# A change to a kernel

A Trainium2 kernel in Tile for eight cores. Each change is traced through the code before it is run; then its result is given, and at the end why.

## The inputs

From the reference program:

~~~python
D_MODEL = 1024
BATCH = 1
SEQ = 256
DEPTH = 2
MIX_WIDTH = D_MODEL
ATT_WIDTH = MIX_WIDTH // 2
FOURIER_WIDTH = MIX_WIDTH - ATT_WIDTH
N_HEADS = 8
HEAD_DIM = ATT_WIDTH // (2 * N_HEADS)
V_HEAD_DIM = 2 * HEAD_DIM
N_FGROUPS = 4
FGROUP_DIM = FOURIER_WIDTH // N_FGROUPS
IN_COLS = 3 * ATT_WIDTH + FOURIER_WIDTH
D_FF = ((8 * D_MODEL + 3 * 256 - 1) // (3 * 256)) * 256
Q_BLOCK = 128
LN_EPS = 1e-5
SUBLN_EPS = 1e-5
ALPHA = (2.0 * DEPTH) ** 0.25
BETA = (8.0 * DEPTH) ** -0.25
LAMBDA_STD = 0.1
DEPTH_2 = 1
N_ATTN_HEADS = 8
HEAD_DIM_2 = 64
ATTN_WIDTH = N_ATTN_HEADS * HEAD_DIM_2
N_CONV_GROUPS = 8
CONV_GROUP_DIM = 64
CONV_WIDTH = N_CONV_GROUPS * CONV_GROUP_DIM
CONV_KSIZE = 3
D_FF_2 = 2816
N_SUBLAYERS = 3
N_MOD = 3
EPS = 1e-6
FFN_RES_WEIGHT = 0.5
MIX_IN_WIDTH = 3 * CONV_WIDTH + 3 * ATTN_WIDTH + 2 * D_MODEL
_drawn_inputs = setup_float32
def setup_float32(seed=0):
    out = dict(first_inputs(seed))
    for name, value in second_inputs(seed + 1).items():
        if name != "x":
            out[name + "_2"] = value
    return out
def setup_float32(seed=0):
    import zlib
    import numpy as np
    out = dict(_drawn_inputs(seed))
    spreads = {}
    factors = {'ln_in_g': 4.515,
     'ln_in_b': 3.253,
     'lam_params': 4.548,
     'subln_g': 8.0,
     'b_f': 8.0,
     'ln1_g': 3.511,
     'ln1_b': 3.409,
     'ln2_g': 3.604,
     'ln2_b': 3.498,
     'norm1_g_2': 8.0,
     'norm2_g_2': 7.262,
     'b_merge_2': 8.0,
     'norm3_g_2': 64.0,
     'final_g_2': 7.961,
     'w_attn_out_2': 3.144}
    for name, (base, spread) in spreads.items():
        noise = np.random.default_rng([zlib.crc32(name.encode()), seed]).standard_normal(out[name].shape)
        drawn = base * np.exp(spread * noise) if base else spread * noise
        out[name] = __import__('jax').numpy.asarray(drawn.astype(out[name].dtype))
    for name, factor in factors.items():
        out[name] = (out[name] * factor).astype(out[name].dtype)
    return out
def setup_inputs():
    return {k: jnp.asarray(v).astype(jnp.bfloat16) for k, v in setup_float32(0).items()}
~~~

## The kernel

This version passes the check below. Parts that the changes do not touch are left out, as marked.

~~~python
import math
import numpy as np
import ml_dtypes
import concourse.bass as bass
from concourse import mybir
BF = mybir.dt.bfloat16
HF = mybir.dt.float16
F32 = mybir.dt.float32
I32 = mybir.dt.int32
ALU = mybir.AluOpType
ACT = mybir.ActivationFunctionType
AX = ("core_a", "core_b", "hbm")
ALPHA = 4.0 ** 0.25
NG = 2
N = 16
TG = 128
# ... lines 17 to 37 left out
def kernel(tc, ins, outs):
    nc = tc.nc
    out = outs[0]
    V, S, T, SY, GP = nc.vector, nc.scalar, nc.tensor, nc.sync, nc.gpsimd
# ... lines 42 to 54 left out
    for tb in range(2):
# ... lines 56 to 65 left out
    with tc.sbuf_pool(name="w", bufs=1) as wp, tc.sbuf_pool(name="a", bufs=2) as ap, tc.sbuf_pool(name="a1", bufs=1) as a1, \
            tc.psum_pool(name="ps", bufs=1) as pp:
        def wt(shape, name, dt=BF):
            return wp.tile(shape, dt, name=name)
        def ps_mm(shape, dt=F32):
            return pp.tile(shape, dt, tag="mm", bufs=4, name="psmm")
        def ps_y(shape, dt=F32):
# ... lines 73 to 80 left out
        S.dma_start(out=cb16[:], in_=cbm_d[:])
# ... lines 82 to 85 left out
        cm = wt([128, 9, 128], "cm", HF)
        S.dma_start(out=cm[:], in_=cmat_d[:])
        ident, i32, i16, i64, iahi, ialo = (cm[:, k] for k in range(6))
        C128, S128, maskneg = cm[:, 6], cm[:, 7], cm[:, 8]
        eps5 = wt([128, 1], "eps5", F32)
        eps6 = wt([128, 1], "eps6", F32)
# ... lines 92 to 109 left out
        win, wo, wg, wu, wd = {}, {}, {}, {}, {}
# ... lines 111 to 156 left out
        wf = wt([128, 2, 64], "wf")
# ... lines 158 to 218 left out
        def pump1(after=None):
# ... lines 220 to 225 left out
        def pump(us, after=None):
            while us > 0 and state["i"] < len(loads):
                us -= pump1(after)
        def pump_to(n, after=None):
# ... lines 230 to 233 left out
        def pv(c0):
            return P[:, c0:c0 + 8]
        def bc(a):
            return a.unsqueeze(2).to_broadcast([128, 8, N])
        def bcn(a):
            return a.unsqueeze(1).to_broadcast([128, 8, N])
# ... lines 240 to 249 left out
        with tc.collective(replica_groups=GROUPS, shared_outs=shared, sems=45) as cc, \
                tc.manual_schedule(engines={E.PE, E.Activation, E.DVE, E.Pool, E.SP}):
            semi = iter(cc.sems)
            def gather(dst, src, pat):
                s = next(semi)
                inc = cc.remote_dma_broadcast_einops(dst, src, remote_sem=s, repeat=pat)
                cc.wait_inc(s, inc, acquire=[dst])
            def ag_x(i, j, xb):
                gather(Xb[i][:, :, j, :], xb.rearrange("p c n -> p (c n)"), "R p f -> S p R f")
# ... lines 259 to 262 left out
            def rs(i, j, part):
                s = next(semi)
# ... lines 265 to 267 left out
            def warm(n):
                ps = ps_mm([128, 512])
                for _ in range(n):
                    T.matmul(ps[:], lhsT=wz[:, 0:128], rhs=wz[:], start=True, stop=True)
            def sumres(res):
                ps = ps_s([128, 8, N])
# ... lines 274 to 279 left out
            def sumr(i, j, st, ps=None):
                fresh = ps is None
                if fresh:
                    ps = ps_s([128, 8, N])
                o = ps[:].rearrange("p c n -> p (c n)")
                for r in range(8):
                    T.matmul(o, lhsT=st, rhs=Rb[i][j][:, r, :], start=(r == 0 and fresh), stop=(r == 7),
                             skip_group_check=True)
                return ps[:]
            def new_h():
                return ap.tile([128, 8, N], F32, name="h", bufs=6)
            def new_xb():
                return ap.tile([128, 8, N], HF, name="xb", bufs=6)
            def new_t():
# ... lines 294 to 301 stand in the diff
                return [st[:, k, :] for k in range(len(srcs))]
            def square(y):
                yb = ap.tile([128, 8, N], BF, name="yb1")
                S.activation(yb[:], y, ACT.Square)
                return yb
            def rinv(st, eps, k=0):
                n, w = st.shape
                r = ap.tile([n, w], F32, name="ln_r", bufs=4)
                S.activation(r[:], st, ACT.Ln, bias=eps[0:n, :])
                bias = {"bias": lnr[k][0:n, :]} if k else {}
                return r, S.activation(r[:], r[:], ACT.Exp, scale=-0.5, **bias)
            H = [None, None]
            def gpt(o, a, b, op):
                return GP.tensor_tensor(o, a, b, op)
            def split_h(j, t):
                hi, lo = new_xb(), new_xb()
                GP.tensor_copy(hi[:], t[:])
                gpt(lo[:], t[:], hi[:], ALU.subtract)
                H[j] = (hi[:], lo[:])
            def ln_first(ys, g, b, pumpB):
                ymr = []
                for j in range(NG):
                    y = ys[j]
                    yb2 = ap.tile([128, 2, 8, N], BF, name="yb2")
                    S.copy(yb2[:, 0], y)
                    S.activation(yb2[:, 1], y, ACT.Square)
                    stm, stq = mean8(yb2[:, 0])[0], mean8(yb2[:, 1])[0]
                    if j == 0:
                        warm(3)
                    m2 = ap.tile([128, N], F32, name="ln_m2")
                    S.activation(m2[:], stm, ACT.Square)
                    m = ap.tile([128, N], F32, name="ln_m")
                    S.copy(m[:], stm)
                    var = ap.tile([128, N], F32, name="ln_var")
                    V.scalar_tensor_tensor(var[:], stq, 1e-5, m2[:], ALU.add, ALU.subtract)
                    r = ap.tile([128, N], F32, name="ln_r", bufs=4)
                    S.activation(r[:], var[:], ACT.Ln)
                    S.activation(r[:], r[:], ACT.Exp, scale=-0.5)
                    t, xb = new_t(), new_xb()
                    tt(t[:], y, bcn(m[:]), ALU.subtract)
                    tt(t[:], t[:], bc(g), ALU.mult)
                    tt(t[:], t[:], bcn(r[:]), ALU.mult)
                    last = tt(xb[:], t[:], bc(b), ALU.add)
                    ag_x(0, j, xb[:])
                    if j == 1:
                        pump(pumpB, last)
                    ymr.append((t, xb))
# ... lines 349 to 351 left out
                for j in range(NG):
                    t, xb = ymr[j]
                    mh, = mean8(xb[:])
                    tt(t[:], t[:], bcn(mh), ALU.subtract)
                    gpt(t[:], t[:], bc(b), ALU.add)
                    split_h(j, t)
# ... lines 358 to 377 stand in the diff
                    if j == 1:
                        pump(pumpB, last)
                    tt(t[:], t[:], bcn(mg), ALU.subtract)
                    def post():
                        gpt(t[:], t[:], bcn(r[:]), ALU.mult)
                        gpt(t[:], t[:], bc(bcen), ALU.add)
                        split_h(j, t)
                    posts.append(post)
                posts = []
                def finish():
# ... lines 388 to 405 stand in the diff
                for c in range(8):
                    T.transpose(xt[j][:, c, :], xo[j][:, c * 128:(c + 1) * 128], cb16[0:16, 0, 0:16])
            P0 = wt([128, 16], "P0", F32)
            pt = ps_mm([128, 128], BF)
# ... lines 410 to 423 stand in the diff
                for l in range(2):
                    V.tensor_tensor(lp[:, l], lamr[:, l, 0::2], lamr[:, l, 1::2], ALU.mult)
                ls = wt([128, 4], "ls", F32)
                V.reduce_sum(ls[:], lp[:].rearrange("p l a d -> p (l a) d"), axis=mybir.AxisListType.X)
                S.activation(le[:], ls[:], ACT.Exp)
            def prep_lam2():
                for l in range(2):
                    li = 0.8 - 0.6 * math.exp(-0.3 * l)
                    V.scalar_tensor_tensor(neglam[l][:], le[:, 2 * l + 1:2 * l + 2], -li, le[:, 2 * l:2 * l + 1], ALU.add, ALU.subtract)
            PM = wt([128, 4], "PM", F32)
            def prep_pm():
                pt = ps_mm([128, 4], BF)
# ... lines 436 to 440 left out
            P16 = wt([128, 128], "P16", HF)
            P5 = wt([128, 48], "P5", F32)
            bcen = wt([128, 48], "bcen", F32)
            def prep_p():
                pt = ps_mm([128, 128], BF)
# ... lines 446 to 448 left out
                V.tensor_scalar(P5[:], P[:, 16:64], 2.0 ** -5, None, ALU.mult)
            def prep_p2():
                pm = ps_mm([128, 48])
                T.matmul(pm[:], lhsT=ones, rhs=P16[:, 32:80], start=True, stop=True)
                bm = wt([128, 6], "bm", F32)
                V.reduce_sum(bm[:], pm[:].rearrange("p (a c) -> p a c", c=8), axis=mybir.AxisListType.X)
                V.tensor_tensor(bcen[:].rearrange("p (a c) -> p a c", c=8), P[:, 32:80].rearrange("p (a c) -> p a c", c=8),
                                bm[:].unsqueeze(2).to_broadcast([128, 6, 8]), ALU.subtract)
# ... lines 457 to 460 left out
            def csum(key, w):
                n = w.shape[0]
                cacc[key] = wt([n, 1], f"cacc{len(cacc)}", F32)
                center_sum(w, cacc[key][:])
            def csub(key, w, eng):
                acc, b = cacc[key][:], w.bitcast(BF)
                if eng is S:
                    S.mul(acc, acc, -1.0 / 1024)
                    S.activation(w, b, ACT.Identity, bias=acc)
                elif eng is GP:
                    GP.tensor_scalar(acc, acc, 1.0 / 1024, None, ALU.mult)
                    GP.tensor_tensor(w, b, acc.to_broadcast([w.shape[0], 1024]), ALU.subtract)
                else:
                    V.tensor_scalar(acc, acc, 1.0 / 1024, None, ALU.mult)
                    V.tensor_scalar(w, b, acc, None, ALU.subtract)
            NB = 64
            def bias_mm(pb, cols, v):
                for k, (get, n) in cols:
                    for c in range(8):
                        T.matmul(pb[0:n, k, :], lhsT=get(c), rhs=v[:, c:c + 1].to_broadcast([128, NB]), start=(c == 0), stop=(c == 7))
            Bf = {}
            def ffn_bias(l, v, half):
                w = (wg, wu)[half][l]
                pb = ps_mm([128, 3, NB])
                bias_mm(pb, [(m, (lambda c, m0=m0, mf=mf: w[c // 2][:, c % 2, m0:m0 + mf], mf)) for m, (m0, mf) in enumerate(MF)], v)
                B = ap.tile([128, 3], F32, name=f"Bf{half}")
                V.tensor_copy(B[:, 0:2], pb[:, 0:2, 0])
                V.tensor_copy(B[0:96, 2:3], pb[0:96, 2:3, 0])
                Bf[l, half] = B
            def nat(a, j):
                return a.rearrange("p (s j n) -> p s j n", s=8, j=2)[:, :, j, :]
            def proj1(ps, w, X, ncol, j):
                for c in range(8):
                    m = T.matmul(nat(ps, j), lhsT=w[:, c, 0:ncol], rhs=X[:, :, j, c * N:(c + 1) * N],
                                 start=(c == 0), stop=(c == 7))
                return m
            BANKS = ((0, 4), (4, 6), (6, 8))
            def part_mm(srcs, ws, allocs):
                ys = [al([128, c1 - c0, TG]) for al, (c0, c1) in zip(allocs, BANKS)]
                last = len(srcs) - 1
                for y, (c0, c1) in zip(ys, BANKS):
                    for m in range(len(srcs)):
                        for c in range(c0, c1):
                            T.matmul(y[:, c - c0, :], lhsT=ws[m][:, c * 128:(c + 1) * 128], rhs=srcs[m],
                                     start=(m == 0 and c == c0), stop=(m == last), skip_group_check=True)
                return ys
            def part_send(i, j, ys):
                part = ap.tile([128, 8, 8, N], HF, name="part", tag="part", bufs=2)
                for y, (c0, c1), cp in zip(ys, BANKS, (S.copy, V.tensor_copy, S.copy)):
                    last = cp(part[:, :, c0:c1, :], y[:].rearrange("p c (s n) -> p s c n", s=8))
                rs(i, j, part[:].rearrange("p s c n -> p s (c n)"))
                if j == 1:
                    pump(GAP.get(i, 0.0), last)
                return last
            GAP = {0: 1.4, 2: 1.4, 5: 1.4}
            YA, YB = (ps_y, ps_y, ps_s), (ps_mm, ps_mm, ps_mm)
# ... lines 517 to 523 stand in the diff
                            T.matmul(ps[0:mf, m, :].rearrange("p (s n) -> p s n", s=8), lhsT=w[c // 2][:, c % 2, m0:m0 + mf],
                                     rhs=X[:, :, j, c * N:(c + 1) * N], start=(c == 0), stop=(c == 7))
                def scale_r(t, ps, j, ms, k):
                    n = ms.stop - ms.start
                    V.tensor_tensor(t[0:k, ms], ps[0:k, ms], rows(i, j)[0:k].unsqueeze(1).to_broadcast([k, n, TG]), ALU.mult)
                def silu1(g, j):
                    t = ap.tile([128, 3, TG], F32, name="tg")
                    gc = ap.tile([128, 3, TG], F32, name="gc")
                    for ms, k in MS:
                        scale_r(t, g, j, ms, k)
                        for m in range(ms.start, ms.stop):
                            V.tensor_scalar(gc[0:k, m], t[0:k, m], bg[0:k, m:m + 1], -40.0, ALU.add, ALU.max)
                    for ms, k in MS:
                        S.activation(gc[0:k, ms], gc[0:k, ms], ACT.Exp, scale=-1.0)
                    for ms, k in MS:
                        S.activation(gc[0:k, ms], gc[0:k, ms], ACT.Ln, bias=one1[0:k, :])
                    for ms, k in MS:
                        S.activation(gc[0:k, ms], gc[0:k, ms], ACT.Exp, scale=-1.0, bias=lns[0:k, :])
                    return gc, t
                def silu2(gct):
                    gc, t = gct
                    for ms, k in MS:
                        n = ms.stop - ms.start
                        gpt(t[0:k, ms], t[0:k, ms], bg[0:k, ms].unsqueeze(2).to_broadcast([k, n, TG]), ALU.add)
# ... lines 548 to 553 stand in the diff
                        scale_r(t, u, j, ms, k)
                        for m in range(ms.start, ms.stop):
# ... lines 556 to 562 stand in the diff
                if fin:
# ... lines 564 to 577 stand in the diff
                    csub(("o", 1), wo[1][:], GP)
                aB = glu(cB, uB, 1)
                ysA = part_mm(aA, wdl, YA)
                part_send(i, 0, ysA)
                ysB = part_mm(aB, wdl, YB)
                part_send(i, 1, ysB)
            bt = wt([128, 80], "bt", F32)
            ca = wt([128, 8], "ca", HF)
            mo = wt([128, 9], "mo", F32)
# ... lines 587 to 589 left out
            sh16 = wt([128, 3, 8], "sh16", HF)
            gG = [wt([128, 8], f"gG{k}", F32) for k in range(3)]
            Gs = [wt([128, 8], f"Gs{k}", F32) for k in range(3)]
            def ada_in():
                pt = ps_mm([128, 128], BF)
                T.transpose(pt[:, 0:72], brow[0:72, :], cb16[0:72, 0, 0:72])
                T.transpose(pt[:, 72:80], crow[0:8, :], cb16[0:8, 0, 0:8])
                V.tensor_copy(bt[:], pt[:, 0:80])
                ct = wt([128, 8], "ct", F32)
                V.tensor_scalar(ct[:], bt[:, 72:80], -40.0, None, ALU.max)
                S.activation(ct[:], ct[:], ACT.Exp, scale=-1.0)
                V.tensor_scalar(ct[:], ct[:], 1.0, None, ALU.add)
                V.reciprocal(ct[:], ct[:])
                V.tensor_tensor(ca[:], ct[:], bt[:, 72:80], ALU.mult)
            def ada_mm(ms):
                pm = ps_mm([128, len(ms), NB])
                for k, m in enumerate(ms):
# ... lines 607 to 613 stand in the diff
                for k in range(3):
                    V.scalar_tensor_tensor(Gm[k][:], mod[:, 3 * k + 1], 1.0, pv(80 + 8 * k), ALU.add, ALU.mult)
                for k in range(3):
                    V.tensor_scalar(Gs[k][:], Gm[k + 1][:] if k < 2 else pv(104), 2.0 ** -8, None, ALU.mult)
                    V.tensor_tensor(gG[k][:], gatem[k], Gs[k][:], ALU.mult)
            Bm1 = wt([128, 3], "Bm1", F32)
            def mix_bias(k0, k1):
                pb = ps_mm([128, 3, NB])
# ... lines 622 to 632 stand in the diff
                pss = [[ps_y([128, 256]) for _ in range(2)], [ps_s([128, 256]) for _ in range(2)]]
                pqv, pk, pu = ps_mm([128, 256]), ps_mm([64, 256]), ps_mm([128, 256])
                qT = a1.tile([64, 256], HF, name="qT")
                kT = a1.tile([64, 256], HF, name="kT")
                vT = a1.tile([128, 256], HF, name="vT")
                uT = a1.tile([128, 256], HF, name="uT")
                tk, tq, tu = (a1.tile([n, 256], F32, name=f"t{k}") for k, n in (("k", 64), ("q", 128), ("u", 128)))
# ... lines 640 to 652 stand in the diff
                        scaled(tk, pk, j)
                        S.activation(nat(kT[:], j), nat(tk[:], j), ACT.Identity, bias=Bm[0:64, 0:1])
                        scaled(tq, pqv, j)
                        V.tensor_scalar(nat(qT[:], j), nat(tq[0:64], j), Bm[0:64, 1:2], qscale, ALU.add, ALU.mult)
                        if j == 0:
                            scaled(tu, pu, j)
                for qb in range(2):
                    for cp in range(2):
                        T.matmul(pss[qb][cp][:], lhsT=ident, rhs=sd[:, qb, :], start=True, stop=False,
                                 skip_group_check=True)
                if l == 0:
                    proj1(pu[:], wuu, X, 128, 0)
                    S.mul(qT[:], pqv[0:64, :], qscale)
# ... lines 666 to 673 stand in the diff
                                 rhs=kT[32 * cp:32 * cp + 32, :], start=False, stop=True, skip_group_check=True)
                proj1(pu[:], wuu, X, 128, 1)
                mx = a1.tile([128, 4], F32, name="mx")
                sm = a1.tile([128, 4], F32, name="sm")
                e = a1.tile([128, 2, 2, 256], HF, name="e", tag="u1")
                D = a1.tile([128, 4, 128], HF, name="D", tag="u2")
                rr = a1.tile([128, 4], F32, name="rr")
                for qb in range(2):
                    for cp in range(2):
                        ix = qb * 2 + cp
                        V.tensor_reduce(out=mx[:, ix:ix + 1], in_=pss[qb][cp][:], axis=mybir.AxisListType.X, op=ALU.min)
                        S.activation(e[:, qb, cp, :], pss[qb][cp][:], ACT.Exp, bias=mx[:, ix:ix + 1], scale=-1.0,
# ... lines 686 to 704 stand in the diff
                        for cp in range(2):
                            T.matmul(pas[qb][:, kb, :], lhsT=e[:, qb, cp, kb * 128:(kb + 1) * 128],
                                     rhs=D[:, 2 * qb + cp, :], start=(cp == 0), stop=(cp == 1))
                def dscale(eng, k):
                    if k % 2:
                        V.tensor_scalar(D[:, k, :], ident, rr[:, k:k + 1], neglam[l][:], ALU.mult, ALU.mult)
                    elif eng is V:
                        V.tensor_scalar(D[:, k, :], ident, rr[:, k:k + 1], None, ALU.mult)
                    else:
                        S.mul(D[:, k, :], ident, rr[:, k:k + 1])
                V.reciprocal(rr[:, 0:2], sm[:, 0:2])
# ... lines 716 to 728 stand in the diff
                V.tensor_copy(v[:], pvt[:])
# ... lines 730 to 738 stand in the diff
                qs = [slice(0, 128), slice(128, 256)]
                pos = [ps_mm([64, 128]) for _ in range(2)]
                for qb in range(2):
                    for kb in range(2):
                        T.matmul(pos[qb][:], lhsT=v[:, kb, :], rhs=aT[:, qb, kb, :], start=(kb == 0), stop=(kb == 1))
                    S.activation(osq[:, qs[qb]], pos[qb][:], ACT.Square)
                psts = [ps_s([64, 128]) for _ in range(2)]
                pf2 = ps_y([128, 256])
                k = 0
                for ab in range(2):
                    for tb in range(2):
                        T.matmul(pf2[64:128, :], lhsT=uab[:, tb, ab * 64:(ab + 1) * 64], rhs=cs[:, 2 * ab + tb, :],
                                 start=(k == 0), stop=(k == 3))
                        k += 1
                for qb in range(2):
                    T.matmul(psts[qb][:], lhsT=cb16[0:64, 1, 0:64], rhs=osq[:, qs[qb]], start=True, stop=True)
                    S.activation(orr[:, qs[qb]], psts[qb][:], ACT.Ln, scale=16.0, bias=eps5[0:64, :])
# ... lines 756 to 761 stand in the diff
                S.activation(af[64:128, :], pf2[64:128, :], ACT.Identity, bias=PM[64:128, l:l + 1])
# ... lines 763 to 788 stand in the diff
            def ln_rms_hop(i):
                res = [sumres(h) for h in H]
# ... lines 791 to 830 stand in the diff
                if fill0:
                    fill0()
                hs = [None, None]
                def head(j):
                    ps = sumr(i, j, st)
                    t, xb, h = new_t(), new_xb(), new_h()
                    tt(t[:], ps, bc(gG[k - 1][:]), ALU.mult)
                    tt(xb[:], t[:], HG[j][:], ALU.add)
                    ag_x(i + 1, j, xb[:])
                    t = new_t()
# ... lines 841 to 848 stand in the diff
                    h = H[j]
                    def post():
                        HG[j] = new_h()
                        gpt(HG[j][:], h, bc(Gs[k][:]), ALU.mult)
                    posts.append(post)
                posts = []
                def finish():
# ... lines 856 to 870 stand in the diff
            def mixer_bias(ks):
                pb = ps_mm([128, 5, NB])
                ws = (wmC, wmB, wmA, wmGa, wmGb)
                bias_mm(pb, [(k, (lambda c, w=ws[k]: w[:, c, :], 128)) for k in ks], sh16[:, 1])
                if ks[0] == 0:
                    V.tensor_copy(Bm2[:, 0:3], pb[:, 0:3, 0])
                else:
                    V.tensor_tensor(Bm2[:, 3:5], pb[:, 3:5, 0], P[:, 112:114], ALU.add)
            fin = rms_hop(4, i16, 1, 6.5, True, None, lambda: mixer_bias((0, 1, 2)))
            X = Xb[5]
            pz = [ps_y([128, 128]), ps_y([128, 256])]
            T.matmul(pz[0][:], lhsT=ident, rhs=maskneg, start=True, stop=False, skip_group_check=True)
            T.matmul(pz[1][:, 128:256], lhsT=ident, rhs=maskneg, start=True, stop=False, skip_group_check=True)
            pqv, pkc, pcc = ps_mm([128, 256]), ps_mm([128, 256]), ps_mm([128, 256])
            tk, tq, tc_ = (a1.tile([128, 256], F32, name=f"t{k}") for k in ("k2", "q", "u"))
            qT = a1.tile([64, 256], HF, name="qT")
            kT = a1.tile([64, 256], HF, name="kT")
            for j in range(NG):
                proj1(pkc[:], wmC, X, 128, j)
                proj1(pqv[:], wmB, X, 128, j)
                if j == 0:
                    fin()
                proj1(pcc[:], wmA, X, 128, j)
                for t, ps in ((tk, pkc), (tq, pqv), (tc_, pcc)):
# ... lines 895 to 897 left out
                    elif t is tq:
                        V.tensor_scalar(nat(qT[:], j), nat(tq[0:64], j), Bm2[0:64, 1:2], 0.125, ALU.add, ALU.mult)
            mixer_bias((3, 4))
            vT = a1.tile([128, 256], HF, name="vT")
            T.matmul(pz[1][:], lhsT=qT[:, 128:256], rhs=kT[:, :], start=False, stop=True, skip_group_check=True)
            T.matmul(pz[0][:], lhsT=qT[:, 0:128], rhs=kT[:, 0:128], start=False, stop=True, skip_group_check=True)
            V.tensor_scalar(vT[64:128, :], tq[64:128], Bm2[64:128, 1:2], None, ALU.add)
# ... lines 905 to 915 left out
            for z, p, _, n in zs:
# ... lines 917 to 943 left out
            pvt = ps_mm([128, 2, 64], HF)
            for tb in range(2):
                T.transpose(pvt[:, tb, :], vT[64:128, tb * 128:(tb + 1) * 128], cm[64:128, 0, 64:128])
            v = a1.tile([128, 2, 64], HF, name="v")
            S.copy(v[:], pvt[:])
            warm(4)
            pat1, pat0 = ps_mm([128, 256], HF), ps_mm([128, 128], HF)
            aT2 = ap.tile([128, 384], HF, name="aT2", bufs=1)
            for b in (1, 2):
                T.transpose(pat1[:, (b - 1) * 128:b * 128], aa[:, b * 128:(b + 1) * 128], ident)
            T.transpose(pat0[:], aa[:, 0:128], ident)
            V.tensor_copy(aT2[:, 128:384], pat1[:])
            S.copy(aT2[:, 0:128], pat0[:])
            po = ps_mm([128, 256])
# ... lines 958 to 960 left out
            S.copy(af[64:128, :], po[64:128, :])
# ... lines 962 to 964 left out
            def gate_clamp(k):
                for j in range(NG):
                    V.tensor_tensor(nat(sg[k][:], j), nat(pgs[k][:], j), Rr[5 % 4][:, j], ALU.mult)
                V.tensor_scalar(sg[k][:], sg[k][:], Bm2[:, 3 + k:4 + k], -40.0, ALU.add, ALU.max)
            gate_clamp(1)
            V.scalar_tensor_tensor(yc[:], vp[:, 2:258], P[0:64, 116:117], yc[:], ALU.mult, ALU.add)
            last = V.tensor_tensor(af[0:64, :], yc[:], cb[:], ALU.mult)
            gather(Mb[0:64], af[0:64, :], "R p f -> S p R f")
            pump(2.5, last)
# ... lines 974 to 978 left out
            def branch(k, p0, j):
                py = ps_mm([128, 8, N])
                for r in range(8):
                    T.matmul(py[:], lhsT=wca[p0:p0 + 64, r, :], rhs=nat(Mb[p0:p0 + 64, r, :], j), start=(r == 0), stop=(r == 7))
                mt = ap.tile([128, 8, N], F32, name=f"m{k}")
# ... lines 984 to 986 left out
            mgs = []
            for j in range(NG):
                ma = branch(0, 0, j)
                mg = ap.tile([128, 8, N], HF, name="mg")
                V.tensor_tensor(mg[:], ma[:], mbs[j][:], ALU.add)
                mgs.append(mg)
# ... lines 993 to 999 stand in the diff
                t, h, xf = new_t(), new_h(), ap.tile([128, N, 4, 2], HF, name="xf")
                tt(t[:], ps, bc(gatem[2]), ALU.mult)
                tt(h[:], t[:], H[j], ALU.add)
                yb = square(h[:])
                yield
                t = new_t()
                tt(t[:], ps, bc(gG[2][:]), ALU.mult)
                tt(xf[:].rearrange("p n c b -> p (c b) n"), t[:], HG[j][:], ALU.add)
                yield
                st = ps_mm([64, N])
                for c in range(8):
                    T.matmul(st[:], lhsT=ones[:, 0:64], rhs=yb[:, c], start=(c == 0), stop=(c == 7))
                vc, junk = ap.tile([64, 1], F32, name="vcol"), ap.tile([64, N], F32, name="junk")
                V.tensor_tensor_reduce(out=junk[:], in0=st[:], in1=pick[:], scale=1.0, scalar=1e-6, op0=ALU.mult,
                                       op1=ALU.add, accum_out=vc[:])
                pt = ps_mm([64, 2, 128], HF)
                for b in range(2):
                    T.transpose(pt[:, b, :], xf[:, :, :, b].rearrange("p n c -> p (n c)"), ident)
                r = ap.tile([64, 1], F32, name="rcol")
                GP.tensor_tensor(r[:], vc[:], mhalf[0:64, :], ALU.pow)
                yield
# ... lines 1021 to 1023 left out
                yield
            a, b = final(0), final(1)
            for ch in (a, a, b, a, b, b, a, b):
                next(ch)
        for j in range(NG):
            SY.dma_start(out=out[0].rearrange("(s j n) (c d) -> j (n c) s d", s=8, j=2, c=4)[j], in_=Ob[:, j])
~~~

## The check

Each version is built for the chip and then run in the instruction-level simulator with its race detector on. The run must end, and the outputs must be finite and agree with the reference within bounds. A version can fail by a data race, a semaphore race, a deadlock, NaN or inf, wrong values, a read of memory that it has not written, or a refusal by the build. The simulator fills memory that was never written with NaN and refuses most reads of bytes that still belong to an earlier tile. Tile gives a tile its slot at its first write; tiles of one tag take their slots in the order in which the code first writes them, while other ready work may be reordered; a deadlock over slots is found when the kernel is built. The race detector takes semaphore waits and drains, with what follows from them, as order. Queue order serves between TensorE's matmuls and transposes, except in the row-tile case below; on another engine it does not order a compute instruction's write after an earlier compute instruction's read, whatever the distance. It also counts as data races, when nothing orders them, two engines on one PSUM bank and 32-partition quadrant, reads included; two matmuls from different row tiles of one tiling mode into one bank and quadrant; and two Pool instructions in which different Q7 cores both read or both write the same 16 partitions, the cores being counted from each operand's start partition. A wait on an engine's compute instruction covers its earlier compute instructions. Most reads of SBUF or PSUM bytes last written under another tensor's name are refused, padding included.

## Change 1, to the kernel above

~~~diff
--- before.py
+++ after.py
@@ -294,8 +294,8 @@
                 return ap.tile([128, 8, N], F32, name="hc", bufs=4)
             def tt(o, a, b, op):
                 return V.tensor_tensor(o, a, b, op)
-            def mean8(*srcs):
-                st = ps_mm([128, len(srcs), N])
+            def mean8(*srcs, tag=ps_mm):
+                st = tag([128, len(srcs), N])
                 for k, src in enumerate(srcs):
                     for c in range(8):
                         T.matmul(st[:, k, :], lhsT=ones, rhs=src[:, c], start=(c == 0), stop=(c == 7))
@@ -358,20 +358,20 @@
             def ln_hop(i, st, g, bcen, pumpB, seq, fill0=None, fill1=None, cen=None):
                 res = [sumres(h) for h in H]
                 if cen is not None:
-                    center_a(cen)
+                    csum(("d", cen, 0), wd[cen][0])
                 if fill0:
                     fill0()
                 hs = [None, None]
                 def head(j):
                     y = sumr(i, j, st, res[j])
-                    xb, t = new_xb(), new_t()
+                    xb = new_xb()
                     tt(xb[:], y, bc(g), ALU.mult)
                     ag_x(i + 1, j, xb[:])
-                    tt(t[:], y, bc(g), ALU.mult)
-                    hs[j] = (xb, t, y)
+                    hs[j] = [xb, new_t(), y, square(y)]
+                def keep(j):
+                    tt(hs[j][1][:], hs[j][2], bc(g), ALU.mult)
                 def tail(j):
-                    xb, t, y = hs[j]
-                    yb = square(y)
+                    xb, t, y, yb = hs[j]
                     st, mg = mean8(yb[:], xb[:])
                     r, last = rinv(st, eps5, 5)
                     ag_r(i + 1, j, r[:])
@@ -388,18 +388,20 @@
                     tail(1)
                     for p in posts:
                         p()
-                if seq:
-                    head(0)
-                    fill1()
-                    head(1)
-                    tail(0)
-                    return finish
                 head(0)
                 head(1)
+                keep(0)
+                keep(1)
                 tail(0)
+                if seq:
+                    fill1()
+                    return finish
+                fill1()
                 finish()
                 if cen is not None:
-                    csub(("d", cen, 1), wd[cen][1], V)
+                    csum(("d", cen, 1), wd[cen][1])
+                    for k in range(2):
+                        csub(("d", cen, k), wd[cen][k], V)
             pump_to(n_start)
             xt = [pp.tile([128, 8, N], BF, tag="s", bufs=2, name="pss") for _ in range(NG)]
             for j in range(NG):
@@ -410,14 +412,15 @@
             T.transpose(pt[:, 0:16], prow0[:], cb16[0:16, 0, 0:16])
             V.tensor_copy(P0[:], pt[:, 0:16])
             ln_first([x[:] for x in xt], P0[:, 0:8], P0[:, 8:16], 11.5)
-            AB = [wt([128, 128], f"AB{l}", HF) for l in range(2)]
+            ABt = wt([128, 2, 128], "AB", HF)
+            AB = [ABt[:, l] for l in range(2)]
             neglam, subg = [wt([128, 1], f"nl{l}", F32) for l in range(2)], [wt([64, 1], f"sg{l}", F32) for l in range(2)]
             def prep_ab():
+                p = ps_mm([128, 2, 2, 64])
                 for l in range(2):
-                    p = ps_mm([128, 2, 64])
-                    T.matmul(p[:, 0], lhsT=C128, rhs=wf[:, l], start=True, stop=True)
-                    T.matmul(p[:, 1], lhsT=S128, rhs=wf[:, l], start=True, stop=True)
-                    S.copy(AB[l][:], p[:].rearrange("p a b -> p (a b)"))
+                    T.matmul(p[:, l, 0], lhsT=C128, rhs=wf[:, l], start=True, stop=True)
+                    T.matmul(p[:, l, 1], lhsT=S128, rhs=wf[:, l], start=True, stop=True)
+                return lambda: S.copy(ABt[:], p[:].rearrange("p l a b -> p l (a b)"))
             le = wt([128, 4], "le", F32)
             def prep_lam():
                 lp = wt([128, 2, 2, 32], "lp", F32)
@@ -517,7 +520,7 @@
             def ffn(i, l, cen=None, fin=None):
                 X = Xb[i]
                 lns = lnsc[1 if l == "b" else 0]
-                bg, bu = Bf[l, 0], Bf[l, 1]
+                bg = Bf[l, 0]
                 def mms(ps, w, j):
                     for m, (m0, mf) in enumerate(MF):
                         for c in range(8):
@@ -548,6 +551,7 @@
                     for ms, k in MS:
                         gpt(gc[0:k, ms], t[0:k, ms], gc[0:k, ms], ALU.mult)
                 def glu(gct, u, j):
+                    bu = Bf[l, 1]
                     gc, t = gct[0], ap.tile([128, 3, TG], F32, name="tu_")
                     act = ap.tile([128, 3, TG], HF, name="act")
                     for ms, k in MS:
@@ -556,7 +560,7 @@
                             V.scalar_tensor_tensor(act[0:k, m], t[0:k, m], bu[0:k, m:m + 1], gc[0:k, m], ALU.add, ALU.mult)
                     return [act[0:mf, m, :] for m, (_, mf) in enumerate(MF)]
                 wdl = wd[l]
-                gA, gB, uA, uB = (ps_mm([128, 3, TG]) for _ in range(4))
+                gA = ps_mm([128, 3, TG])
                 if cen is not None:
                     center_b(cen)
                 mms(gA, wg[l], 0)
@@ -564,14 +568,17 @@
                     fin()
                 cA = silu1(gA, 0)
                 silu2(cA)
+                gB = ps_mm([128, 3, TG])
                 mms(gB, wg[l], 1)
                 cB = silu1(gB, 1)
                 if cen is not None:
                     csub(("d", cen, 2), wd[cen][2], V)
                 if l == 0:
                     csum(("o", 1), wo[1][:])
+                uA = ps_mm([128, 3, TG])
                 mms(uA, wu[l], 0)
                 aA = glu(cA, uA, 0)
+                uB = ps_mm([128, 3, TG])
                 mms(uB, wu[l], 1)
                 silu2(cB)
                 if l == 0:
@@ -607,7 +614,7 @@
                     for c in range(8):
                         T.matmul(pm[:, k, :], lhsT=wada[c // 2][:, c % 2, m * 128:(m + 1) * 128],
                                  rhs=ca[:, c:c + 1].to_broadcast([128, NB]), start=(c == 0), stop=(c == 7))
-                V.tensor_copy(mo[:, ms[0]:ms[-1] + 1], pm[:, :, 0])
+                return lambda: V.tensor_copy(mo[:, ms[0]:ms[-1] + 1], pm[:, :, 0])
             def ada_out():
                 V.tensor_tensor(mod[:].rearrange("p a c -> p (a c)"), Ab[:].rearrange("p r m -> p (r m)"), bt[:, 0:72], ALU.add)
                 V.tensor_copy(sh16[:], mod[:, 0::3])
@@ -622,11 +629,8 @@
                 wqv, wk, wuu = win[1]
                 bias_mm(pb, [(k, (lambda c, w=w: w[:, c, :], n)) for k, (w, n) in enumerate(((wk, 64), (wqv, 128), (wuu, 128)))][k0:k1],
                         P16[:, 64:72])
-                if k0 == 0:
-                    V.tensor_copy(Bm1[0:64, 0:1], pb[0:64, 0:1, 0])
-                    V.tensor_copy(Bm1[:, 1:2], pb[:, 1:2, 0])
-                else:
-                    V.tensor_copy(Bm1[:, 2:3], pb[:, 2:3, 0])
+                V.tensor_copy(Bm1[0:64, 0:1], pb[0:64, 0:1, 0])
+                V.tensor_copy(Bm1[:, 1:3], pb[:, 1:3, 0])
             def mix1(hop, l, Bm=None, fin=None):
                 X = Xb[hop]
                 wqv, wk, wuu = win[l]
@@ -640,13 +644,11 @@
                 qscale = -(32.0 ** -0.5)
                 def scaled(t, ps, j):
                     V.tensor_tensor(nat(t[:], j), nat(ps[:], j), Rr[hop % 4][0:t.shape[0], j], ALU.mult)
-                if l == 1:
-                    ada_in()
                 for j in range(NG):
                     proj1(pk[:], wk, X, 64, j)
+                    proj1(pqv[:], wqv, X, 128, j)
                     if j == 0 and fin:
                         fin()
-                    proj1(pqv[:], wqv, X, 128, j)
                     if l == 1:
                         if j == 0:
                             proj1(pu[:], wuu, X, 128, j)
@@ -666,8 +668,6 @@
                     V.tensor_copy(kT[:], pk[:])
                     csum(("o", 0), wo[0][:])
                     prep_lam()
-                else:
-                    mix_bias(2, 3)
                 for qb in range(2):
                     for cp in range(2):
                         T.matmul(pss[qb][cp][:], lhsT=qT[32 * cp:32 * cp + 32, qb * 128:(qb + 1) * 128],
@@ -686,19 +686,10 @@
                                      accum_out=sm[:, ix:ix + 1])
                 if l == 0:
                     csub(("o", 0), wo[0][:], GP)
-                    V.tensor_copy(vT[64:128, :], pqv[64:128, :])
                     prep_lam2()
                 else:
-                    scaled(tu, pu, 1)
-                    V.tensor_scalar(vT[64:128, :], tq[64:128], Bm[64:128, 1:2], None, ALU.add)
-                pvt = ps_mm([128, 2, 64], HF)
-                for tb in range(2):
-                    T.transpose(pvt[:, tb, :], vT[64:128, tb * 128:(tb + 1) * 128], cm[64:128, 0, 64:128])
-                if l == 0:
-                    prep_ab()
-                else:
-                    ada_mm(range(0, 3))
-                pas = [ps_mm([128, 2, 128]) for _ in range(2)]
+                    adac = ada_mm(range(0, 3))
+                pas = [ps_mm([128, 2, 128])]
                 aT = a1.tile([128, 2, 2, 128], HF, name="aT", tag="u3")
                 def pa_mm(qb):
                     for kb in range(2):
@@ -716,13 +707,27 @@
                 dscale(V, 0)
                 dscale(V, 1)
                 pa_mm(0)
+                if l == 1:
+                    scaled(tu, pu, 1)
+                    V.tensor_scalar(vT[64:128, :], tq[64:128], Bm[64:128, 1:2], None, ALU.add)
+                else:
+                    V.tensor_copy(vT[64:128, :], pqv[64:128, :])
+                    V.tensor_copy(uT[:], pu[:])
+                pvt = ps_mm([128, 2, 64], HF)
+                for tb in range(2):
+                    T.transpose(pvt[:, tb, :], vT[64:128, tb * 128:(tb + 1) * 128], cm[64:128, 0, 64:128])
+                if l == 0:
+                    abc = prep_ab()
+                pas.append(ps_mm([128, 2, 128]))
                 V.reciprocal(rr[:, 2:4], sm[:, 2:4])
                 dscale(S, 2)
                 dscale(V, 3)
                 pa_mm(1)
                 if l == 0:
-                    S.copy(uT[:], pu[:])
+                    abc()
                 else:
+                    adac()
+                    adac = ada_mm(range(3, 6))
                     S.activation(uT[:], tu[:], ACT.Identity, bias=Bm[:, 2:3])
                 V.tensor_copy(aT[:, 0], pas[0][:])
                 v = a1.tile([128, 2, 64], HF, name="v")
@@ -730,9 +735,11 @@
                 S.copy(aT[:, 1], pas[1][:])
                 pf = ps_mm([128, 2, 128])
                 for tb in range(2):
-                    T.matmul(pf[:, tb, :], lhsT=uT[:, tb * 128:(tb + 1) * 128], rhs=AB[l][:], start=True, stop=True)
+                    T.matmul(pf[:, tb, :], lhsT=uT[:, tb * 128:(tb + 1) * 128], rhs=AB[l], start=True, stop=True)
                 uab = a1.tile([128, 2, 128], HF, name="uab")
                 V.tensor_copy(uab[:], pf[:])
+                if l == 1:
+                    adac()
                 af = a1.tile([128, 256], HF, name="af")
                 osq = a1.tile([64, 256], BF, name="osq")
                 orr = a1.tile([64, 256], F32, name="orr")
@@ -756,6 +763,8 @@
                 if l == 0:
                     prep_pm()
                     prep_p()
+                else:
+                    adac = ada_mm(range(6, 9))
                 for qb in range(2):
                     S.activation(orr[:, qs[qb]], orr[:, qs[qb]], ACT.Exp, scale=-0.5)
                     V.scalar_tensor_tensor(af[0:64, qs[qb]], pos[qb][:], subg[l][:], orr[:, qs[qb]], ALU.mult, ALU.mult)
@@ -763,26 +772,22 @@
                 if l == 0:
                     ln_bias(0, 0)
                 else:
-                    ada_mm(range(3, 9))
+                    adac()
                     gather(Ab[:], mo[:], "R p f -> S p R f")
                 ysA = part_mm([nat(af[:], 0)], [wo[l][:]], YA)
                 part_send(hop, 0, ysA)
                 ysB = part_mm([nat(af[:], 1)], [wo[l][:]], YB)
                 part_send(hop, 1, ysB)
-            def center_a(l):
-                for k in range(2):
-                    csum(("d", l, k), wd[l][k])
-                csub(("d", l, 0), wd[l][0], V)
             def center_b(l):
                 csum(("d", l, 2), wd[l][2])
             def ln_bias(l, half):
                 ffn_bias(l, P16[:, 32 + 8 * l:40 + 8 * l], half)
             mix1(0, 0)
-            ln_hop(0, ident, P5[:, 0:8], bcen[:, 0:8], 6.8, False, lambda: [prep_p2(), ln_bias(0, 1)], cen=0)
+            ln_hop(0, ident, P5[:, 0:8], bcen[:, 0:8], 6.8, False, prep_p2, lambda: ln_bias(0, 1), cen=0)
             ffn(1, 0, 0)
-            fin = ln_hop(1, i32, P5[:, 32:40], bcen[:, 32:40], 9.0, True, None, lambda: mix_bias(0, 2))
+            fin = ln_hop(1, i32, P5[:, 32:40], bcen[:, 32:40], 9.0, True, ada_in, lambda: mix_bias(0, 3))
             mix1(2, 1, Bm1, fin)
-            ln_hop(2, ident, P5[:, 8:16], bcen[:, 8:16], 7.5, False, lambda: [ln_bias(1, k) for k in range(2)], cen=1)
+            ln_hop(2, ident, P5[:, 8:16], bcen[:, 8:16], 7.5, False, lambda: ln_bias(1, 0), lambda: ln_bias(1, 1), cen=1)
             ada_out()
             ffn(3, 1, 1)
             HG = [None, None]
@@ -791,40 +796,47 @@
                 gGl, bGl = wt([128, 8], "gGl", F32), wt([128, 8], "bGl", F32)
                 tt(gGl[:], pv(56), Gm[0][:], ALU.mult)
                 tt(bGl[:], pv(72), Gm[0][:], ALU.mult)
-                def chain(j):
+                c = [{}, {}]
+                def first(j):
                     y = sumr(i, j, i32, res[j])
                     yb = square(y)
-                    t, t2, xb, h = new_t(), new_t(), new_xb(), new_h()
+                    t, t2 = new_t(), new_t()
                     tt(t[:], y, bc(gGl[:]), ALU.mult)
                     tt(t2[:], y, bc(pv(56)), ALU.mult)
-                    yield
-                    r, _ = rinv(mean8(yb[:])[0], eps5)
-                    yield
-                    tt(t[:], t[:], bcn(r[:]), ALU.mult)
-                    tt(xb[:], t[:], bc(bGl[:]), ALU.add)
+                    c[j] = dict(t=t, t2=t2, r=rinv(mean8(yb[:], tag=ps_y)[0], eps5)[0])
+                def tr(j, k):
+                    tt(c[j][k][:], c[j][k][:], bcn(c[j]["r"][:]), ALU.mult)
+                def send(j):
+                    xb = new_xb()
+                    tt(xb[:], c[j]["t"][:], bc(bGl[:]), ALU.add)
                     ag_x(i + 1, j, xb[:])
-                    yield
-                    tt(t2[:], t2[:], bcn(r[:]), ALU.mult)
-                    tt(h[:], t2[:], bc(pv(72)), ALU.add)
-                    yb2 = square(h[:])
-                    yield
-                    r2, last = rinv(mean8(yb2[:])[0], eps6)
+                def hval(j):
+                    h = new_h()
+                    tt(h[:], c[j]["t2"][:], bc(pv(72)), ALU.add)
+                    H[j] = h[:]
+                    c[j]["q"] = square(h[:])
+                def second(j):
+                    r2, last = rinv(mean8(c[j]["q"][:], tag=ps_y)[0], eps6)
                     ag_r(i + 1, j, r2[:])
                     if j == 1:
                         pump(8.0, last)
-                    H[j] = h[:]
-                    yield
                     HG[j] = new_h()
-                    gpt(HG[j][:], h[:], bc(Gs[0][:]), ALU.mult)
-                    yield
-                a, b = chain(0), chain(1)
-                for k, ch in enumerate((a, a, a, b, a, b, b, b, a, a)):
-                    next(ch)
-                    if k in (7, 8):
-                        ffn_bias("a", sh16[:, 0], k - 7)
+                    gpt(HG[j][:], H[j], bc(Gs[0][:]), ALU.mult)
+                first(0)
+                tr(0, "t")
+                send(0)
+                first(1)
+                tr(0, "t2")
+                tr(1, "t")
+                hval(0)
+                send(1)
+                tr(1, "t2")
+                hval(1)
+                ffn_bias("a", sh16[:, 0], 0)
+                second(0)
                 def finish():
-                    next(b)
-                    next(b)
+                    second(1)
+                    ffn_bias("a", sh16[:, 0], 1)
                 return finish
             fin = ln_rms_hop(3)
             def rms_hop(i, st, k, pumpB, seq, fill0=None, fill1=None):
@@ -841,8 +853,9 @@
                     tt(t[:], ps, bc(gatem[k - 1]), ALU.mult)
                     tt(h[:], t[:], H[j], ALU.add)
                     H[j] = h[:]
+                    hs[j] = square(h[:])
                 def tail(j):
-                    r, last = rinv(mean8(square(H[j])[:])[0], eps6, 8)
+                    r, last = rinv(mean8(hs[j][:])[0], eps6, 8)
                     ag_r(i + 1, j, r[:])
                     if j == 1:
                         pump(pumpB, last)
@@ -856,15 +869,12 @@
                     tail(1)
                     for p in posts:
                         p()
-                if seq:
-                    head(0)
-                    fill1()
-                    head(1)
-                    tail(0)
-                    return finish
                 head(0)
                 head(1)
                 tail(0)
+                fill1()
+                if seq:
+                    return finish
                 finish()
             ffn(4, "a", fin=fin)
             Bm2 = wt([128, 5], "Bm2", F32)
@@ -993,7 +1003,7 @@
             for j in range(NG):
                 ys = part_mm([mgs[j][:]], [wout[:]], YA if j == 0 else YB)
                 part_send(5, j, ys)
-            rms_hop(5, ident, 2, 6.0, False, lambda: [ffn_bias("b", sh16[:, 2], k) for k in range(2)])
+            rms_hop(5, ident, 2, 6.0, False, lambda: ffn_bias("b", sh16[:, 2], 0), lambda: ffn_bias("b", sh16[:, 2], 1))
             ffn(6, "b")
             def final(j):
                 ps = sumr(6, j, i64)
~~~

### Trace

1. The hunks, in order.
 - mean8: takes a PSUM allocator argument, default `ps_mm`.
 - ln_hop: one `csum` replaces `center_a`. `square(y)` moves into head and the write of `t` into `keep`. `fill1` runs after `tail(0)` in both modes. `csum` k=1 and `csub` k=0,1 run after `finish()`.
 - AB: one tile [128,2,128]. prep_ab writes one PSUM tile [128,2,2,64] and returns its copy.
 - ffn: three of the four "mm" tiles (gB, uA, uB) are requested later, and `bu` is read inside glu.
 - ada_mm: returns its copy of `pm` into `mo`.
 - mix_bias: one call for all three columns.
 - mix1: ada_in leaves, pqv j=0 goes before `fin()`, pvt and the second `pas` come later, ada_mm runs in three parts.
 - Calls: new fill0/fill1 arguments.
 - ln_rms_hop: generators become functions, with mean8 on `ps_y`.
 - rms_hop: the square moves into head, and the order of fills changes.

2. ln_hop slots. Tag "s" has bufs=2 and `res` takes both. `keep(0)` and `keep(1)` are the last reads of y, and both precede `tail(0)` and any return, so mix1's `ps_s` tiles find them free. Tag "yb1" sits in pool `ap` with bufs=2: head(0) and head(1) fill both, tail(0) frees one, and the second waits for tail(1). Between them mix1 calls no `square` before `fin()`, so no third tile is needed. `new_t()` tiles are first written in keep, two of four slots.

3. y is read by VectorE (`tt(xb...)`), by ScalarE (`square`), then by VectorE again. A VectorE–ScalarE pair on one bank × quadrant is a collision, as the Trainium skill's PSUM page says, reads included. All three accesses name one tile, and Tile serializes same-bank pairs of two engines within a tensor. Each `tt` has one PSUM input (g is in SBUF), which is legal for VectorE.

4. Centring of wd. `csum` for key ("d",cen,0) precedes `csub` for 0, and `csum` for 1 sits directly before the loop that reads `cacc` of 0 and 1. Key 2 stays in ffn. The first consumer, `part_mm(aA, wdl, YA)`, is later than all three. center_sum's body is left out, but its arguments keep their form.

5. prep_ab. Each of four matmuls has start=True into its own 64 columns. A start clears bits over the bank, not data, and none of them accumulates, so the four results stand. 2·2·64·4 = 1024 bytes fit one bank. "p l (a b)" gives [128,2,128], the shape of ABt. `AB[l]` is now an AP, and the reader changed to `rhs=AB[l]`. Layer 1 reads ABt[:,1], written by the same copy in layer 0.

6. mix1, l=0, "mm" slots (4). pk is freed by the kT copy; pqv and pu stay. pas[0] is third. `V.tensor_copy(vT...)` and `V.tensor_copy(uT...)` free pqv and pu. Then pvt, p and pas[1] make four live. `abc()` frees p, the aT copies free both pas and the v copy frees pvt. pf needs a slot after `abc()`, which waits only for matmuls already ahead of pf on TensorE. No cycle.

7. mix1, l=1. pk and pqv j=0 are live at `fin()`, and tail(1)'s mean8 makes three; its reads finish inside tail, so pu fits. After j=1, `scaled(tk...)` and `scaled(tq...)` free pk and pqv. Live next: pu, pm(0-2), pas[0]. `scaled(tu, pu, 1)` frees pu before pvt is filled; pas[1] makes pm, pas[0], pvt, pas[1], exactly four.
 Does ada_mm(3..5), which would be a fifth, block? `adac()` precedes it in code and frees pm; that copy waits only for the first ada matmuls, which lie before pa_mm(0). pf then needs one of pas[0], pvt, pas[1]; their copies are emitted before it and wait only for earlier TensorE work. Closed: no cycle.

8. Does `mo` reach the gather complete? The first `adac()` writes 0:3, the second (after uab) 3:6, the third 6:9, directly before `gather(Ab[:], mo[:]...)`. Each lambda holds its own pm and ms. pos takes two slots and ada_mm(6..8) a third; all are freed before the YB parts need three.

9. `scaled(tu, pu, 1)` before `uT` gives both halves of tu: j=0 in the loop, j=1 after pa_mm(0). vT reads tq[64:128], complete after j=1. Rr[2] is next rewritten at hop 6, far later.

10. ada_in now runs as fill0 of ln_hop(1). It used to run at the start of mix1(2), ahead of `fin()` and so ahead of pump(9.0). Between the two places only tail(0) and a fill run, and tail pumps only for j == 1, so no load of brow or crow lies between in the printed code. ca still precedes ada_mm.

11. mix_bias(0, 3) reads wuu of win[1] before the pump of tail(1), where mix_bias(2, 3) and the projection into pu came after it. wqv and wk were already read that early. Whether wuu's load is issued with theirs stands in left-out lines (111 to 233); the printed lines show no fault, but this stays open. Bm1: column 0 rows 0:64 and columns 1:3 are written, and only `Bm[0:64, 0:1]`, `Bm[0:64, 1:2]`, `Bm[64:128, 1:2]` and `Bm[:, 2:3]` are read.

12. ffn. A slot is given at first write, so the later requests do not alter demand: gA, then `fin()`'s pb, then gB. In ffn(4,"a") `Bf["a",1]` is set in `fin()`, and `bu = Bf[l, 1]` now stands in glu, after it. `bg` was set by `ffn_bias("a", ..., 0)` before finish. In the other calls both halves precede ffn, because every fill1 given runs before the hop ends and none is None.

13. ln_rms_hop. Calls by hand: first(0) writes t, t2 and r; tr(0,"t"); send(0). first(1); tr(0,"t2"); tr(1,"t"); hval(0); send(1); tr(1,"t2"); hval(1). Each multiply by r precedes its add. "hc": four tiles, four slots. "yb1": hval(0) needs first(0)'s square, already read by mean8; hval(1) likewise. "ln_r": four tiles in four slots. The ps_y slots were emptied by ffn(3)'s part_send, and each mean8 is consumed at once by rinv.
 H is replaced in hval, after `res` has read the old pair. The gather order x0, x1, r0, r1 is unchanged, so the semaphores keep their partners.

14. rms_hop. `hs[j] = square(h[:])` takes the two yb1 slots, read in tail(0) and in finish. The "s" reads end in head. "h": two H and two HG live, two new H make six; a new HG waits for readers already emitted. mixer_bias((0,1,2)) writes Bm2 before `fin()` and before the first read.

15. Weighing. Slots, values and first writes close on the printed lines. The riskiest new demand is the fourth and next "mm" tile in mix1 l=1, closed by `adac()` standing before `ada_mm(range(3, 6))`. The one remaining risk is the earlier read of wuu, which would fail as unwritten memory if its load came only with the later pump. The forecast is a pass.

Verdict before the run: it passes the check (chance of passing: 83 in 100).

### Result

The version passed the check.

## Why change 1 passed

A near version read memory that it had not written, or went out of bounds:

~~~text
concourse.bass_interp.WorkerFailure: Worker process crashed during simulation: 1 (exit code 1), 2 (exit code 1), 3 (exit code 1), 4 (exit code 1), 5 (exit code 1), 6 (exit code 1), 7 (exit code 1), 8 (exit code 1)
Worker 1 raised RuntimeError: Attempt to read data for sbuf tensor Bm1_423 (id: 144) accessed memory that's uninitialized
(The other workers' errors are in this exception's `raised`, and on stderr.)
~~~

From that version to this one:

~~~diff
--- before.py
+++ after.py
@@ -630,9 +630,6 @@
                 bias_mm(pb, [(k, (lambda c, w=w: w[:, c, :], n)) for k, (w, n) in enumerate(((wk, 64), (wqv, 128), (wuu, 128)))][k0:k1],
                         P16[:, 64:72])
-                if k0 == 0:
-                    V.tensor_copy(Bm1[0:64, 0:1], pb[0:64, 0:1, 0])
-                    V.tensor_copy(Bm1[:, 1:2], pb[:, 1:2, 0])
-                else:
-                    V.tensor_copy(Bm1[:, 2:3], pb[:, 2:3, 0])
+                V.tensor_copy(Bm1[0:64, 0:1], pb[0:64, 0:1, 0])
+                V.tensor_copy(Bm1[:, 1:3], pb[:, 1:3, 0])
             def mix1(hop, l, Bm=None, fin=None):
                 X = Xb[hop]
~~~

The place that broke in the near version is the bias tile `Bm1` for the second mixer. The call is now `mix_bias(0, 3)`, and the separate call `mix_bias(2, 3)` is gone. With `k0 == 0`, the old branch copies only column 0 (rows 0:64) and column 1. The `else` branch, which alone wrote column 2, is never entered.

The line that keeps it right is `V.tensor_copy(Bm1[:, 1:3], pb[:, 1:3, 0])`, which writes columns 1 and 2 on all 128 partitions. Column 2 is read by `S.activation(uT[:], tu[:], ACT.Identity, bias=Bm[:, 2:3])`. The matmuls fill `pb` for k = 0, 1, 2, with n = 64, 128, 128, so both copies read only written rows.

The near version differs only in these copies. It kept the `if k0 == 0` branch, so column 2 had no writer, and its run stopped with "Attempt to read data for sbuf tensor Bm1_423 ... uninitialized". The message does not name the instruction; the `uT` activation is the only printed reader of column 2. The rule, that most reads of never-written SBUF are refused, this one of `Bm1` among them, comes from the check and the message.

On a chip. No chip run of this version is shown, and a pass in the simulator leaves that open.

The trace in hindsight. The forecast was right. Step 11 decided it: it lists the columns of `Bm1` written and read, and that is where the near version failed.

Step 10 is wrong in one sentence: "Between the two places only tail(0) and a fill run". `ada_in` is now fill0, so `head(0)`, `head(1)`, `keep(0)` and `keep(1)` run there too. None of them pumps, so the step's conclusion stands.

Step 15's "riskiest new demand" weighs slots, and the near run did not fail on it. That run shows the uncovered third column of `Bm1` as a real failure, closed by the `1:3` copy.

Step 2's slots, step 5's 1024 bytes, step 7's four live tiles and step 13's four "hc" and four "ln_r" tiles recount correctly.

The doubt of step 11, that wuu might not yet be loaded, rested on left-out lines; the pass settles it for the simulator. Step 4 rested on the left-out body of center_sum.

To carry over. When calls that each fill part of a tile are merged into one, run the callee's branches with the new arguments and check that every column read later still has a writer.
